# Hybrid HGRN and differential-attention layer for a prompt with paged decode

A Trainium2 kernel in Tile, and a series of changes to it. Each change is traced through the code, then its result is given.

The kernel normalises and transposes the tokens and splits inputs and weights into high and low F32R parts. It then streams the input and output projections through TensorE, one group of weight rows per slot of the main loop. When a projection block ends, `block_done` spawns generators for attention, HGRN and decode, which `step_threads` resumes by slot numbers and flags. Decode reads 16 key pages and 16 value pages per sample on the sync queue. VectorE forms the scores in `page_step`, and TensorE applies the weights in `value_step`. `Clock` models time only to choose the order in which the code issues work. The last loop chains each engine's instructions in that order, and pool slots and tracked dependencies do the rest.

## The inputs

The reference program's inputs, by name, type and shape:

~~~text
x_prompt: float32 [1, 512, 2048]
x_sample: float32 [8, 1, 2048]
cache_k: float32 [1, 160, 128, 8, 128]
cache_v: float32 [1, 160, 128, 8, 128]
state_hgrn: float32 [1, 8, 8, 128, 128]
page_table: int32 [8, 16]
meta_tokens: float32 [16, 2048]
rel_bias: float32 [32, 8]
hgrn_lb: float32 [2, 1024]
norm_g: float32 [1, 2048]
w_in: float32 [1, 2048, 8192]
hgrn_norm_g: float32 [1, 128]
diff_norm_g: float32 [1, 128]
diff_lambda: float32 [1, 4, 64]
w_out: float32 [1, 2048, 2048]
final_norm_g: float32 [2048]
~~~

## The kernel

This version passes the check below. Parts that the changes do not touch are left out, as marked.

~~~python
import math
from contextlib import ExitStack
import numpy as np
import concourse.bass as bass
import concourse.tile as tile
from concourse import mybir
from concourse._compat import with_exitstack
F32 = mybir.dt.float32
F32R = mybir.dt.float32r
U32 = mybir.dt.uint32
I32 = mybir.dt.int32
AF = mybir.ActivationFunctionType
ALU = mybir.AluOpType
AX = mybir.AxisListType
P = 128
D = 2048
KC = D // P
SEQ = 512
NS = 8
NM = 16
CK = NM + SEQ + NS
CQ = SEQ + NS
S0 = SEQ
K0 = NM + SEQ
NKEY = NM + SEQ
H = 8
NPG = 16
NPHYS = 160
CHUNK = 64
EPS = 1e-6
NEG = -1e30
LAM_INIT = 0.8 - 0.6 * math.exp(-0.3 * 0)
W = 656
def rel_bucket(n):
    n = np.maximum(n, 0)
    nl = np.maximum(n, 16).astype(np.float32)
    large = 16 + (np.log(nl / np.float32(16)) / np.float32(math.log(128 / 16)) * np.float32(16)).astype(np.int32)
    return np.where(n < 16, n, np.minimum(large, 31))
# ... lines 39 to 56 left out
OF = W
NOH = W + 3 * P
class Clock:
    LATENCY = 0.07
    def __init__(self):
        self.now = dict.fromkeys(("pe", "dve", "act", "pool", "dma"), 0.0)
        self.written, self.read = {}, {}
        self.rings = {}
        self.held = [(0.0, 0.0)]
        self.pool_held = 0.0
    def __getitem__(self, e):
        return self.now[e]
    def tile(self, t, tag, bufs):
        ring = self.rings.setdefault(tag, [])
        name = t.tensor.name
        if len(ring) == bufs:
            old = ring.pop(0)
            self.read[name] = max(self.read.get(old, (0.0, ""))[0], self.written.get(old, (0.0, ""))[0]), ""
        ring.append(name)
        return t
    def port(self, t):
        for a, b in self.held:
            if a <= t < b:
                t = b
        return t
    def issue(self, e, cost, outs, ins, latency=0.08, shared=False):
        start = self.now[e]
        for table, aps in ((self.written, ins + outs), (self.read, outs)):
# ... lines 85 to 100 left out
        end += latency
        for ap in ins:
            n = ap.tensor.name
            self.read[n] = max(self.read.get(n, (0.0, "")), (end, e))
        for ap in outs:
            self.written[ap.tensor.name] = end, e
    def arrive(self, ap, mb):
        start = max(self.now["dma"], self.now["pe"], self.now["dve"])
        self.now["dma"] = start + mb * 3.0
        self.written[ap.tensor.name] = self.now["dma"] + 2.0, "dma"
class Counted:
    def __init__(self, eng, clock, name):
        self.eng, self.clock, self.name = eng, clock, name
    def __getattr__(self, op):
        f = getattr(self.eng, op)
        def call(*a, **k):
            r = f(*a, **k)
            aps = [x for x in a if hasattr(x, "free_size")]
            outs = [x for x in (k.get("out"), k.get("accum_out")) if x is not None]
            if "out" not in k:
                outs.append(aps.pop(0))
            ins = aps + [x for n, x in k.items() if hasattr(x, "free_size") and n not in ("out", "accum_out")]
            n = max(ins[0].free_size(), 1) if op == "tensor_reduce" else (outs[-1] if "out" not in k else outs[0]).free_size()
            late, shared = 0.08, False
            from_psum = any(in_psum(x) for x in ins + outs)
            wide = [x for x in ins if x.free_size() > 1 and not in_psum(x)]
            if self.name == "pe":
                late = 0.165
                if op == "transpose":
                    t = 0.11
                elif ap_dtype(ins[0]) == F32R:
                    t = max(0.11, n / 2400 + 0.0115)
                else:
                    t = 2 * max(0.118, n / 1200 + min(ins[0].free_size(), P) / 1200)
                    if ins[0].partition_size() == 64:
                        t /= 2
                    if ins[0].free_size() == 32:
                        t /= 4
            elif self.name == "dve":
                two = op in ("scalar_tensor_tensor", "tensor_tensor_reduce")
                one = op in ("tensor_scalar", "tensor_copy") and not from_psum
                t = (0.13 if two or op == "tensor_scalar" else 0.075) + n / (1920 if one else 960) * (2 if op == "tensor_tensor_scan" else 1)
                if op == "tensor_tensor_reduce":
                    t += 0.13
                shared = len(wide) >= 2 or one and n > 64
            elif self.name == "act":
                t = n / 1200 + (0.055 if from_psum else 0.095) + (0.09 if hasattr(k.get("scale"), "free_size") or k.get("accum_out") is not None else 0)
            else:
                t = 0.07 + n / 430
            self.clock.issue(self.name, t, outs, ins, late, shared)
            return r
        return call
def in_psum(ap):
    return ap.space == bass.MemoryType.PSUM
def ap_dtype(ap):
    return ap.dtype
@with_exitstack
def layer_kernel(ctx: ExitStack, tc: tile.TileContext, A):
    nc = tc.nc
    PSUM = bass.MemoryType.PSUM
    cp = ctx.enter_context(tc.tile_pool(name="const", bufs=1))
    big = ctx.enter_context(tc.tile_pool(name="big", bufs=1))
    wp = ctx.enter_context(tc.tile_pool(name="wp", bufs=2))
    mp = ctx.enter_context(tc.tile_pool(name="mp", bufs=1))
    sm = ctx.enter_context(tc.tile_pool(name="sm", bufs=2))
    psd = ctx.enter_context(tc.tile_pool(name="psd", bufs=3, space=PSUM))
    pst = ctx.enter_context(tc.tile_pool(name="pst", bufs=2, space=PSUM))
    pss = ctx.enter_context(tc.tile_pool(name="pss", bufs=2, space=PSUM))
    psv = ctx.enter_context(tc.tile_pool(name="psv", bufs=1, space=PSUM))
    dr = ctx.enter_context(tc.tile_pool(name="dr", bufs=1, space=bass.MemoryType.DRAM))
    clock = Clock()
    V, G, T = Counted(nc.vector, clock, "dve"), Counted(nc.gpsimd, clock, "pool"), Counted(nc.tensor, clock, "pe")
    load, store = nc.sync.dma_start, nc.scalar.dma_start
    EXPLN = "natural_log_exp_and_others"
    table = [None]
    def expln():
        if table[0] != EXPLN:
            nc.scalar.preload_act_table_set(EXPLN)
            table[0] = EXPLN
            clock.now["act"] += 1.3
    class Act(Counted):
        def activation(self, out, in_, func, **k):
            if func in (AF.Exp, AF.Ln):
                expln()
            elif func in (AF.Silu, AF.Sigmoid):
                if table[0] != func:
                    clock.now["act"] += 1.3
                table[0] = func
            return Counted.__getattr__(self, "activation")(out, in_, func, **k)
    S = Act(nc.scalar, clock, "act")
    expln()
    def tp(name):
        return clock.tile(pst.tile([P, 512], F32, name=name, tag="tp"), "tp", 2)
    def sc(name):
        return clock.tile(pss.tile([P, 512], F32, name=name, tag="sc"), "sc", 2)
    pre = ctx.enter_context(ExitStack())
    hw = pre.enter_context(tc.tile_pool(name="pre", bufs=1))
    ident = cp.tile([P, P], F32, name="ident")
# ... lines 199 to 201 left out
    def load_x(j):
        xs[j] = hw.tile([P, D], F32, name=f"x{j}", tag=f"L{j % 4}")
        load(out=xs[j], in_=A["x_prompt"][0, j * P:(j + 1) * P, :])
    grow = hw.tile([1, D], F32, name="grow", tag="grow")
    store(out=grow, in_=A["norm_g"])
    rowg = hw.tile([KC, P], F32, name="rowg", tag="rowg")
    store(out=rowg, in_=A["norm_g"][0].rearrange("(k p) -> k p", p=P))
    xs4 = hw.tile([NM + NS, D], F32, name="x4", tag="L3")
# ... lines 210 to 214 left out
    ones = cp.tile([P, P], F32, name="ones")
    G.memset(ones, 1.0)
    eps = cp.tile([P, 1], F32, name="eps")
    G.memset(eps, EPS)
    gB = hw.tile([P, D], F32, name="gB", tag="gB")
    warm = psv.tile([P, 512], F32, name="warm", tag="pv")
    def keep_warm(n):
        for _ in range(n):
            T.matmul(warm[:, :P], ones, ones, start=True, stop=True)
    GK = 4
    NKB, NPB = 3, 2
    NG = KC // GK
    LEAD = 3
    def win(o):
        return A["w_in"][0, :, o * P:(o + 1) * P]
    HQ, HF, HI, HG, AQ, AK, AV, AG = (8 * i for i in range(8))
    blocks = []
    MID = NM + SEQ // 2
# ... lines 233 to 247 left out
    NIN = len(blocks)
    LASTP = ((0, 256), (256, CQ))
    for n in range(KC):
        blocks.append((f"o{n}", A["w_out"][0, :, n * P:(n + 1) * P], ((0, 256), (256, CQ)) if n < KC - 1 else LASTP))
    NB = len(blocks)
    raws, parts, psums = {}, {}, {}
    def load_raw(i):
        b, z = divmod(i, 2)
        if b < NB:
            raws[i] = wp.tile([P, KC // 2, P], F32, name="raw", tag="raw", bufs=3)
            clock.arrive(raws[i], 0.5)
            (store if i > 2 else load)(out=raws[i], in_=blocks[b][1][z * D // 2:(z + 1) * D // 2, :].rearrange("(k p) n -> p k n", p=P))
    def split(u):
# ... lines 261 to 265 left out
        hi = clock.tile(wp.tile([P, GK, P], F32R, name="hi", tag="hi", bufs=4), "hi", 4)
        lo = clock.tile(wp.tile([P, GK, P], F32R, name="lo", tag="lo", bufs=4), "lo", 4)
# ... lines 268 to 272 left out
    def group(u, mh, ml, only=None):
# ... lines 274 to 276 left out
        if b not in psums:
            psums[b] = [clock.tile(psd.tile([P, c1 - c0], F32, name="ps", tag="ps"), "ps", 3) for c0, c1 in halves]
# ... lines 279 to 290 left out
    xh = [big.tile([P, GK, CK], F32R, name=f"xh{g}", tag=f"xh{g}") for g in range(NG)]
    xl = [big.tile([P, GK, CK], F32R, name=f"xl{g}", tag=f"xl{g}") for g in range(NG)]
    junk = mp.tile([P, D], mybir.dt.bfloat16, name="junk", tag="aq")
    turn = [0]
    stats = {}
    def norm_stat(j):
        n = xn[j]
        ss = stats[j] = sm.tile([P, 1], F32, name="ss", bufs=5)
        S.activation(junk[:n], xs[j][:n], AF.Square, accum_out=ss[:n])
        S.activation(ss[:n], ss[:n], AF.Ln, scale=1.0 / D, bias=eps[:n])
        S.activation(ss[:n], ss[:n], AF.Exp, scale=-0.5)
    def norm_scale(j, q):
        cs = slice(q * 512, (q + 1) * 512)
        V.scalar_tensor_tensor(xs[j][:, cs], xs[j][:, cs], stats[j], gB[:, cs], op0=ALU.mult, op1=ALU.mult)
    def to_columns(j, g):
        turn[0] += 1
        t = (tp if turn[0] % 2 else sc)("t_x")
        for kk in range(GK):
            T.transpose(t[:, kk * P:(kk + 1) * P], xs[j][:, (g * GK + kk) * P:(g * GK + kk + 1) * P], ident)
        t3 = t.rearrange("p (k c) -> p k c", c=P)
        cs = slice(NM + j * P, NM + (j + 1) * P)
        S.copy(xh[g][:, :, cs], t3)
        V.tensor_tensor(xl[g][:, :, cs], t3, xh[g][:, :, cs].bitcast(F32), op=ALU.subtract)
# ... lines 314 to 324 left out
    tg = psd.tile([P, 512], F32, name="t_gx", tag="ps")
    T.transpose(tg[:, 0:KC], rowg, ident[:KC, :KC])
    gx = hw.tile([P, KC], F32, name="gx", tag="gx")
# ... lines 328 to 330 left out
    t = psd.tile([P, 512], F32, name="t_xs", tag="ps")
# ... lines 332 to 343 left out
    x24 = hw.tile([P, KC, 24], F32, name="x24", tag="x24")
    V.tensor_tensor(x24, t[:, :KC * 24].rearrange("p (k c) -> p k c", c=24), gx.unsqueeze(2).to_broadcast([P, KC, 24]), op=ALU.mult)
    def small_columns(g):
        for c0, c1, s0, s1 in ((0, NM, 0, NM), (K0, CK, NM, NM + NS)):
            xv = x24[:, g * GK:(g + 1) * GK, s0:s1]
            G.tensor_copy(xh[g][:, :, c0:c1], xv)
            G.tensor_tensor(xl[g][:, :, c0:c1], xv, xh[g][:, :, c0:c1].bitcast(F32), op=ALU.subtract)
# ... lines 351 to 395 left out
    rows = hw.tile([18, P], F32, name="rows", tag="rows")
# ... lines 397 to 399 left out
    oh = hw.tile([33, NOH], F32, name="oh", tag="oh")
    load(out=oh, in_=A["oh"])
    relb = hw.tile([33, H], F32, name="relb", tag="relb")
    V.memset(relb[32:33, :], NEG)
    load(out=relb[0:32, :], in_=A["rel_bias"])
    dl = hw.tile([P, 256], F32, name="dl", tag="dl")
    load(out=dl, in_=A["diff_lambda"].rearrange("a b c -> a (b c)").to_broadcast([P, 256]))
    ptab = cp.tile([1, P], I32, name="ptab")
    load(out=ptab, in_=A["page_table"].rearrange("(o s) p -> o (s p)", o=1))
    cst = cp.tile([P, P + CK], F32, name="cst")
# ... lines 410 to 412 left out
    dp = hw.tile([P, 2, 64], F32, name="dp", tag="dp")
    dlv = dl.rearrange("p (a b c) -> p a b c", a=2, b=2)
    nlam = cp.tile([P, 1], F32, name="nlam")
    lb = cp.tile([P, H], F32, name="lb")
    lb1 = cp.tile([P, H], F32, name="lb1")
    bm = cp.tile([P, 3, H], F32, name="bm")
    bdec = cp.tile([P, NPG, 2 * H], F32, name="bdec")
    b_far, b_near, b_new = bm[:, 0, :], bm[:, 1, :], bm[:, 2, :]
    rowd = dr.tile([H, W], F32, name="rowd")
    skew = dr.tile([H, P * W], F32, name="skew")
    gat = cp.tile([P, 1], F32, name="gat")
    cols = cp.tile([P, 18], F32, name="cols")
    ghg = cols[:, 16:17]
    def small_constants():
# ... lines 427 to 431 left out
        dsum = sm.tile([P, 2], F32, name="dsum", bufs=1)
        V.tensor_reduce(dsum, dp, axis=AX.X, op=ALU.add)
        lbm = sm.tile([P, H], F32, name="lbm", bufs=1)
        lbe = sm.tile([P, 2, H], F32, name="lbe", bufs=1)
# ... lines 436 to 441 left out
        brow = hw.tile([H, W], F32, name="brow", tag="brow")
# ... lines 443 to 469 left out
    KA = 3
    aq = mp.tile([P, H, CQ], F32, name="aq")
    ak = [None] * H
    hgm = [None] * H
    akS = cp.tile([P, NS, H], F32, name="akS")
    avS = cp.tile([P, NS, H], F32, name="avS")
    oSa = cp.tile([P, NS, H], F32, name="oSa")
    oSh = cp.tile([P, H, NS], F32, name="oSh")
    wnew = cp.tile([P, NS, H], F32, name="wnew")
    snew = cp.tile([P, NS, H, 2], F32, name="snew")
    gSh = cp.tile([P, H, NS], F32, name="gSh")
    gSa = cp.tile([P, H, NS], F32, name="gSa")
    amask = [cp.tile([P, P], F32, name=f"am{i}") for i in range(2)]
    ktail = [cp.tile([P, 2 * NM], F32, name=f"kt{i}") for i in range(2)]
    for a in amask + ktail:
        G.memset(a, 0.0)
    slot = [0]
    flags = {}
    threads = []
    pages = []
    def flag(name):
        flags[name] = slot[0]
    def spawn(gen, *after, first=False):
        threads.insert(0 if first else len(threads), [gen, list(after), 0])
    def step_threads():
        ran = False
        for th in list(threads):
            if th[2] > slot[0] or any(flags.get(f, slot[0]) >= slot[0] for f in th[1]):
                continue
            ran = True
            try:
                w = next(th[0])
                th[2] = slot[0] + (w if isinstance(w, int) else 1)
                th[1] = [] if w is None or isinstance(w, int) else [w] if isinstance(w, str) else list(w)
            except StopIteration:
                threads.remove(th)
        return ran
    LATE, SOON = (3.0, 1.5, 4.0, 4.0), 0.0
    def fill():
        ph = 0 if "av0" not in flags else 1 if "attn7" not in flags else 2 if "hgrn7" not in flags else 3
        while clock["dve"] < clock["pe"] + LATE[ph]:
            i = done[0]
            if i < len(kloaded) and any(clock.written[t.tensor.name][0] > clock["pe"] + SOON for t in (kloaded[i], qbs[ksteps[i][0]])):
                break
            if not page_step():
                break
    def later(slots, **k):
        def gen():
            yield slots
            store(**k)
        spawn(gen())
    qd = dr.tile([NS, H * P], F32, name="qd")
    hvd = [dr.tile([NS, P], F32, name=f"hvd{h}") for h in range(H)]
    ck = A["cache_k"][0].rearrange("g t h d -> g t (h d)")
    cv = A["cache_v"][0].rearrange("g t h d -> g t (h d)")
    scs, qbs, ws, accs = {}, {}, {}, {}
    VB = 2
    NVB = NPG // VB
    ksteps = [(s, g) for s in range(NS) for g in range(NPG)]
    vsteps = [(s, n) for s in range(NS) for n in range(NVB)]
    kloaded, vloaded = [], []
    done, vdone = [0], [0]
    def load_page(src, i, tag, bufs):
        t = pg.tile([P, H * P], F32, name="pgt", tag=tag, bufs=bufs)
        r = nc.sync.value_load(ptab[0:1, i:i + 1], min_val=0, max_val=NPHYS - 1)
        load(out=t, in_=src[bass.ds(r, 1), :, :].rearrange("o t c -> (o t) c"))
        clock.arrive(t, 0.5)
        return t
    def load_keys(upto):
        while len(kloaded) < min(upto, len(ksteps)):
            kloaded.append(load_page(ck, len(kloaded), "kp", NKB))
    def load_values():
        n = len(vloaded)
        if n < len(vsteps):
            s, m = vsteps[n]
            vloaded.append([load_page(cv, s * NPG + m * VB + i, "pg", NPB) for i in range(VB)])
    half = [0]
    def load_q(s):
        if s < NS:
            qbs[s] = pg.tile([P, H * P], F32, name="qb", tag="qb")
            clock.arrive(qbs[s], 0.5)
            load(out=qbs[s], in_=qd[s:s + 1, :].to_broadcast([P, H * P]))
    def page_step():
        i = done[0]
        if i >= len(ksteps):
            return False
        s, g = ksteps[i]
        z = half[0]
        if z == 0:
            if flags.get("q", slot[0]) >= slot[0] or g == 0 and (s >= 2 and f"w{s - 2}" not in flags or s >= KA and f"pv{s - KA}" not in flags):
                return False
            load_keys(i + 1)
            if g == 0:
                scs[s] = sm.tile([P, NPG + 1, 2 * H], F32, name="scd", bufs=2)
        pt = kloaded[i]
        if z == 0:
            V.tensor_tensor(pt, pt, qbs[s], op=ALU.mult)
        else:
            V.tensor_reduce(scs[s][:, g, :], pt.rearrange("p (a d) -> p a d", d=64), axis=AX.X, op=ALU.add)
        half[0] = 1 - z
        if z:
            if g == NPG - 1:
                load_q(s + 1)
                spawn(softmax_dec(s), "snew", *([f"w{s - 1}"] if s else []))
            done[0] += 1
            load_keys(i + 1 + NKB)
        return True
    def value_step(landed=True):
        n = vdone[0]
        if n >= len(vsteps) or n >= len(vloaded):
            return
        s, m = vsteps[n]
        if flags.get(f"w{s}", slot[0]) >= slot[0] or m == 0 and s and flags.get(f"pv{s - 1}", slot[0]) >= slot[0]:
            return
        if landed and any(clock.written[t.tensor.name][0] > clock["pe"] for t in vloaded[n]):
            return
        po = tp("t_pv")
        wb = [ws[s][:, m * VB + i:m * VB + i + 32 // H, :].rearrange("p g h -> p (g h)") for i in range(VB)]
        for r in range(VB // 2):
            for j in range(4):
                i = 2 * r + j // 2
                T.matmul(po[32 * j:32 * j + 32, :], wb[i], vloaded[n][i][:, j % 2 * 512:(j % 2 + 1) * 512],
                         start=r == 0, stop=r == VB // 2 - 1)
        if m == 0:
            accs[s] = pg.tile([P, 512], F32, name="acc", tag="acc")
            V.tensor_copy(accs[s], po)
        else:
            V.tensor_tensor(accs[s], accs[s], po, op=ALU.add)
        vdone[0] += 1
        load_values()
        if m == NVB - 1:
            spawn(pv_end(s))
    def softmax_dec(s):
        sco = scs[s]
        scp = sco[:, 0:NPG, :]
        V.tensor_tensor(scp, scp, bdec, op=ALU.add)
        V.tensor_copy(sco[:, NPG, :], snew[:, s].rearrange("p h c -> p (h c)"))
        mx = sm.tile([P, 2 * H], F32, name="mx", bufs=1)
        V.tensor_reduce(mx, sco.rearrange("p g a -> p a g"), axis=AX.X, op=ALU.max)
        yield 2
        t = tp("t_mx")
        T.transpose(t[:2 * H, :P], mx, ident)
        m16 = sm.tile([2 * H, 1], F32, name="m16", bufs=1)
        V.tensor_reduce(m16, t[:2 * H, :P], axis=AX.X, op=ALU.max)
        yield 2
        t2 = tp("t_mb")
        T.matmul(t2[:, :2 * H], m16.to_broadcast([2 * H, P]), ident[:2 * H, :2 * H], start=True, stop=True)
        V.tensor_tensor(sco, sco, t2[:, :2 * H].unsqueeze(1).to_broadcast([P, NPG + 1, 2 * H]), op=ALU.subtract)
        yield
        S.activation(sco, sco, AF.Exp)
        yield
        rs = sm.tile([P, 2 * H], F32, name="rs", bufs=1)
        V.tensor_reduce(rs, scp.rearrange("p g a -> p a g"), axis=AX.X, op=ALU.add)
        yield 2
        t3 = tp("t_sum")
        T.matmul(t3[:, :2 * H], ones, rs, start=True, stop=True)
        cf = sm.tile([P, 2 * H], F32, name="cf", bufs=1)
        V.tensor_tensor(cf, t3[:, :2 * H], sco[:, NPG, :], op=ALU.add)
        V.reciprocal(cf, cf)
        c1 = cf.rearrange("p (h c) -> p h c", c=2)[:, :, 1]
        V.tensor_scalar(c1, c1, nlam, None, op0=ALU.mult)
        V.tensor_tensor(sco, sco, cf.unsqueeze(1).to_broadcast([P, NPG + 1, 2 * H]), op=ALU.mult)
        w = sm.tile([P, NPG + 32 // H - 1, H], F32, name="wd", bufs=KA)
        G.memset(w[:, NPG:, :], 0.0)
        scv = sco.rearrange("p g (h c) -> p g h c", c=2)
        V.tensor_tensor(w[:, 0:NPG, :], scv[:, 0:NPG, :, 0], scv[:, 0:NPG, :, 1], op=ALU.add)
        V.tensor_tensor(wnew[:, s, :], scv[:, NPG, :, 0], scv[:, NPG, :, 1], op=ALU.add)
        ws[s] = w
        flag(f"w{s}")
    def pv_end(s):
        yield
        t = tp("t_o")
        for c in range(4):
            T.transpose(t[:, c * P:(c + 1) * P], accs[s][:, c * P:(c + 1) * P], ident)
        parts_ = [bass.AP(tensor=t.tensor, offset=t.offset + o, ap=[list(t.ap[0]), [36, 2], [P + 1, 4]]) for o in (0, 64)]
        V.tensor_copy(oSa[:, s, :].rearrange("p (a c) -> p a c", c=4), parts_[0])
        V.tensor_tensor(oSa[:, s, :].rearrange("p (a c) -> p a c", c=4), oSa[:, s, :].rearrange("p (a c) -> p a c", c=4), parts_[1], op=ALU.add)
        flag(f"pv{s}")
    def decode_q():
        for b in range(2):
            qs = hw.tile([NS, 512], F32, name="qs", tag="t3", bufs=2)
# ... lines 651 to 655 left out
        load_q(0)
        load_keys(NKB)
        load_values()
        flag("q")
        yield
    def decode_snew():
        pr = sm.tile([P, NS, H], F32, name="pr", tag="pr", bufs=1)
        G.tensor_tensor(pr, aq[:, :, S0:S0 + NS].rearrange("p h s -> p s h"), akS, op=ALU.mult)
        yield
        for c in range(2):
            cs = slice(c * 64, (c + 1) * 64)
            t = tp("t_sn")
            T.matmul(t[:, :NS * H], ones[cs, :], pr[cs].rearrange("p s h -> p (s h)"), start=True, stop=True)
            V.tensor_tensor(snew[:, :, :, c], b_new.unsqueeze(1).to_broadcast([P, NS, H]),
                            t[:, :NS * H].rearrange("p (s h) -> p s h", h=H), op=ALU.subtract)
        flag("snew")
        yield
    def to_tok(src, h, name, tag, dst, dst_s):
# ... lines 674 to 678 left out
        tok = hw.tile([P, 5, P], F32, name=name, tag=tag, bufs=2)
# ... lines 680 to 685 left out
    def k_out(h):
        to_tok(ak[h], h, "ktok", "t5", A["k_prompt"], A["k_sample"])
        yield
    def norm_chain(o, n, g, name, sq=None):
        if sq is None:
            sq = hw.tile([P, 512], F32, name="sq", tag="t6")[:, :n]
        S.activation(sq, o, AF.Square)
        yield
        t = tp("t_" + name)
        T.matmul(t[:, :n], ones, sq, start=True, stop=True)
        S.activation(sq, t[:, :n], AF.Ln, scale=1.0 / P, bias=eps)
        S.activation(sq, sq, AF.Exp, scale=-0.5)
        yield
        fill()
        V.scalar_tensor_tensor(o, o, g, sq, op0=ALU.mult, op1=ALU.mult)
    avs = {}
    def attn_head(h):
        av = avs[h]
        strip = hw.tile([P, 528], F32, name="strip", tag="t1", bufs=2)
# ... lines 705 to 712 left out
        heads[h] = dict(h=h, strip=strip, vtok=vtok, nm=sm.tile([P, 3, 4], F32, name="nm"),
                        s1=sm.tile([P, 4, 2], F32, name="s1"))
# ... lines 715 to 717 left out
    def attn():
        live = {}
        for n in range(4 * H + 4):
            h, j = divmod(n, 4)
            if n < 4 * H and j == 0:
                if f"head{h}" not in flags or flags[f"head{h}"] >= slot[0]:
                    yield f"head{h}"
                head = heads[h]
            i4, i3, i2, i1 = (live.get(n - d) for d in (4, 3, 2, 1))
            if i4:
                a, jj = i4["head"], i4["j"]
                o = psv.tile([P, 512], F32, name="o", tag="pv")
                for i in range(jj + 1):
                    T.matmul(o[:, :P], a["vtok"][:, i, :], i4["wT"][:, i * P:(i + 1) * P], start=i == 0, stop=False)
                T.matmul(o[:, :P], a["vtok"][0:NM, jj + 1, :], i4["wmT"], start=False, stop=True)
                S.copy(aq[:, a["h"], jj * P:(jj + 1) * P], o[:, :P])
                if jj == 3:
                    flag(f"attn{a['h']}")
                    spawn(norm_chain(aq[:, a["h"], 0:SEQ], SEQ, gat, "ra"), f"attn{a['h']}")
                del live[n - 4]
            if i3:
                a, jj = i3["head"], i3["j"]
                L2 = (jj + 1) * P
                t = tp("t_w")
                for i in range(jj + 1):
                    T.transpose(t[:, i * P:(i + 1) * P], i3["p"][0][:, i * P:(i + 1) * P], ident)
                t2, c2 = (t, L2) if jj < 3 else (tp("t_w2"), 0)
                T.transpose(t2[:NM, c2:c2 + P], i3["p"][0][:, L2:L2 + NM], ident)
                i3["wT"] = hw.tile([P, 512], F32, name="wT", tag="t4", bufs=2)
                S.copy(i3["wT"][:, :L2], t[:, :L2])
                i3["wmT"] = sm.tile([NM, P], F32, name="wmT", tag="wmT")
                S.copy(i3["wmT"], t2[:NM, c2:c2 + P])
            if i1:
                a, L1 = i1["head"], (i1["j"] + 1) * P + NM
                for c in range(2):
                    S.activation(i1["p"][c][:, :L1], i1["p"][c][:, :L1], AF.Exp, bias=a["nm"][:, c, i1["j"]:i1["j"] + 1], scale=-1.0,
                                 accum_out=a["s1"][:, i1["j"], c:c + 1])
            if n < 4 * H:
                L = (j + 1) * P + NM
# ... lines 757 to 767 left out
            if i2:
# ... lines 769 to 771 left out
                r = sm.tile([P, 2], F32, name="r")
                V.reciprocal(r, a["s1"][:, jj, :])
                V.tensor_scalar(r[:, 1:2], r[:, 1:2], nlam, None, op0=ALU.mult)
                S.activation(p1[:, :L1], p1[:, :L1], AF.Copy, scale=r[:, 1:2])
# ... lines 776 to 778 left out
            if n < 4 * H:
                a = head
                x0 = 384 - j * P
                for c in range(2):
                    p = hw.tile([P, NKEY], F32, name=f"p{c}", tag=f"t{2 + c}", bufs=3 - c)
# ... lines 784 to 793 left out
    def tl(n, tag, bufs):
        return hw.tile([P, CK], F32, name=n, tag=tag, bufs=bufs)
    def hgrn(h):
# ... lines 797 to 816 left out
        t = sc("t_hv")
        T.transpose(t[:NS, 0:P], v[:, K0:CK], ident)
        T.transpose(t[:NM, P:2 * P], v[:, 0:NM], ident)
        vt = tp("t_hvt")
        for j in range(4):
            T.transpose(vt[:, j * P:(j + 1) * P], v[:, NM + j * P:NM + (j + 1) * P], ident)
        hv8 = sm.tile([NS, P], F32, name="hv8", tag="wmT")
        S.copy(hv8, t[:NS, 0:P])
        store(out=hvd[h], in_=hv8)
        vkm = sm.tile([NM, 2, P], F32, name="vkm", bufs=1)
        S.copy(vkm[:, 0, :], t[:NM, P:2 * P])
        vtok = hw.tile([P, 4, P], F32, name="hvtok", tag="t5", bufs=2)
        S.copy(vtok.rearrange("p j d -> p (j d)"), vt)
        yield
        sd = pg.tile([P, NS, P], F32, name="sd", tag="sd")
        clock.arrive(sd, 0.5)
        load(out=sd, in_=A["state_hgrn"][0, :, h].rearrange("s k v -> k s v"))
        vb = pg.tile([P, NS, P], F32, name="vb", tag="vb")
        clock.arrive(vb, 0.5)
        load(out=vb, in_=hvd[h].rearrange("(o s) d -> o s d", o=1).to_broadcast([P, NS, P]))
        kt = tp("t_hkt")
# ... lines 838 to 841 left out
        S.copy(vkm[:, 1, :], t[:NM, 0:P])
        ktok = hw.tile([P, 4, P], F32, name="hktok", tag="t4", bufs=2)
        S.copy(ktok.rearrange("p j d -> p (j d)"), kt)
        yield
        t = sc("t_s0")
        T.matmul(t[:, 0:P], vkm[:, 1, :], vkm[:, 0, :], start=True, stop=True)
        st = sm.tile([P, P], F32, name="st", tag="st", bufs=4)
        S.copy(st, t[:, 0:P])
        yield f"hq{h}"
        qe = qes[h]
        o = mp.tile([P, CQ], F32, name="hgm", tag=f"ak{h}")
        hgm[h] = o
        decay = [(sd, eb, i) for i in range(NS)] + [(vb, kx, i) for i in range(NS)]
        prev = None
        for j in range(5):
            if prev:
                am, s0, s1, jj = prev
                op = psv.tile([P, 512], F32, name="ho", tag="pv")
                T.matmul(op[:, :P], vtok[:, jj, :], am, start=True, stop=False)
                q0 = jj * P
                T.matmul(op[:, 0:CHUNK], s0, qe[:, q0:q0 + CHUNK], start=False, stop=False)
                T.matmul(op[:, CHUNK:P], s1, qe[:, q0 + CHUNK:q0 + P], start=False, stop=True)
            if j < 4:
                ks, cs = slice(NM + j * P, NM + (j + 1) * P), slice(j * P, (j + 1) * P)
# ... lines 866 to 871 left out
            prev = None
            if j < 4:
                am = amask[j % 2]
                V.copy_predicated(am, pairm, ap[:, :P])
                q0 = NM + j * P
                s0 = st
                s1 = sm.tile([P, P], F32, name="st", tag="st", bufs=4)
                V.scalar_tensor_tensor(s1, s0, eb[:, q0 + CHUNK - 1:q0 + CHUNK], u0[:, :P], op0=ALU.mult, op1=ALU.add)
                st = sm.tile([P, P], F32, name="st", tag="st", bufs=4)
                V.scalar_tensor_tensor(st, s1, eb[:, q0 + P - 1:q0 + P], u1[:, :P], op0=ALU.mult, op1=ALU.add)
                prev = (am, s0, s1, j)
            for x, y, i in decay[6 * j:6 * j + 6]:
                S.activation(x[:, i, :], x[:, i, :], AF.Copy, scale=y[:, K0 + i:K0 + i + 1])
            if j == 2:
                G.tensor_tensor(sd, sd, vb, op=ALU.add)
            if j == 4:
                later(2, out=A["s_prompt"][0, 0, h], in_=st)
                later(2, out=A["s_sample"][0, :, h].rearrange("s k v -> k s v"), in_=sd)
                t = tp("t_os")
# ... lines 891 to 897 left out
    def evac(ps, dst, name):
        for (c0, c1), p in zip(blocks[bidx[name]][2], ps):
            o_ = 0 if dst.free_size() == CK else NM
            S.activation(dst[:, c0 - o_:c1 - o_], p, AF.Copy, scale=-0.125 if name[:2] == "aq" else 1.0)
    bidx = {b[0]: i for i, b in enumerate(blocks)}
    def block_done(name, ps):
        kind, h = name[:2], int(name[2:]) if name[0] != "o" else 0
        flag(name)
        if kind == "aq":
            evac(ps, aq[:, h, :], name)
            if h == H - 1:
                spawn(decode_q(), name)
        elif kind == "ak":
            ak[h] = mp.tile([P, CK], F32, name=f"ak{h}", tag=f"ak{h}")
            evac(ps, ak[h], name)
            G.tensor_copy(akS[:, :, h], ak[h][:, K0:CK])
            spawn(k_out(h), name)
            if h == H - 1:
                spawn(decode_snew(), name)
        elif kind == "av":
            avs[h] = hw.tile([P, CK], F32, name="av", tag="t0", bufs=1)
# ... lines 919 to 931 left out
        elif kind == "hq":
            qe = qes[h] = hw.tile([P, CQ], F32, name="qe", tag="t3", bufs=2)
# ... lines 934 to 938 left out
        elif kind in ("hg", "ag"):
            g = hw.tile([P, CQ], F32, name="gate", tag="t3", bufs=2)
# ... lines 941 to 947 left out
            else:
                spawn(gate(g, mix, gs[:, h, :]), name)
        else:
            out_block(int(name[1:]), ps)
    def gate(g, mix, gs, last=False):
        e = V if last else G
        e.tensor_tensor(mix[:, 0:SEQ], mix[:, 0:SEQ], g[:, 0:SEQ], op=ALU.mult)
        e.tensor_copy(gs, g[:, S0:CQ])
        yield
    mh, ml = [None] * NG, [None] * NG
    def mixed(k):
        return hgm[k] if k < H else aq[:, k - H, :]
    def mix_split(k, c0, c1):
        g, kk = divmod(k, GK)
        if mh[g] is None:
            mh[g] = big.tile([P, GK, CQ], F32R, name=f"mh{g}", tag=f"xh{g}")
            ml[g] = big.tile([P, GK, CQ], F32R, name=f"ml{g}", tag=f"xl{g}")
        hi, lo = mh[g][:, kk, c0:c1], ml[g][:, kk, c0:c1]
        S.copy(hi, mixed(k)[:, c0:c1])
        V.tensor_tensor(lo, mixed(k)[:, c0:c1], hi.bitcast(F32), op=ALU.subtract)
    def decode_norm(k0):
        o, g, gs = (oSh.rearrange("p h s -> p (h s)"), ghg, gSh) if k0 == 0 else (oSa.rearrange("p s h -> p (s h)"), gat, gSa)
        if k0:
            V.tensor_tensor(wnew, wnew, avS, op=ALU.mult)
            V.tensor_tensor(oSa, oSa, wnew, op=ALU.add)
        sq = sm.tile([P, NS * H], F32, name="sqs", tag="pr", bufs=1)
        yield from norm_chain(o, NS * H, g, "rs", sq)
        flag(f"dnorm{k0}")
    def decode_mix(gg):
        k0 = gg * GK % H
        gs, ov = (gSh, oSh) if gg < 2 else (gSa, oSa.rearrange("p s h -> p h s"))
        gv = gs[:, k0:k0 + GK, :]
        V.tensor_tensor(gv, gv, ov[:, k0:k0 + GK, :], op=ALU.mult)
        V.tensor_copy(mh[gg][:, :, S0:CQ], gv)
        V.tensor_tensor(ml[gg][:, :, S0:CQ], gv, mh[gg][:, :, S0:CQ].bitcast(F32), op=ALU.subtract)
    NQ = 4
    QW = D // NQ
    xr, xsm, stat = {}, {}, {}
    def out_load(q):
        xr[q] = hw.tile([P, 4, QW], F32, name=f"xr{q}", tag=f"xr{q}")
        load(out=xr[q], in_=A["x_prompt"][0, :, q * QW:(q + 1) * QW].rearrange("(j p) d -> p j d", p=P))
        xsm[q] = hw.tile([NS, QW], F32, name=f"xsm{q}", tag=f"xsm{q}")
        load(out=xsm[q], in_=A["x_sample"][:, 0, q * QW:(q + 1) * QW])
    def out_block(n, ps):
        y = hw.tile([P, CQ], F32, name="y", tag="y", bufs=2)
        S.copy(y[:, 0:256], ps[0])
        S.copy(y[:, 256:CQ], ps[1])
        spawn(out_tok(n, y), f"o{n}")
    def squares(q, j0, j1, s):
        for j in range(j0, j1):
            square(xr[q][:, j, :], P, stat[0][:, j, q:q + 1], j % 2)
        if s:
            square(xsm[q], NS, stat[0][:NS, 4, q:q + 1], True)
    def square(x, n, out, on_act):
        if on_act:
            junk = sc("junk")
            S.activation(junk[:n, :QW], x, AF.Square, accum_out=out)
        else:
            V.tensor_tensor_reduce(vjunk[:n], x, x, 1.0, 0.0, op0=ALU.mult, op1=ALU.add, accum_out=out)
    def add_res(n, y, j0, j1, s):
        q, c = divmod(n, KC // NQ)
        cs = slice(c * P, (c + 1) * P)
        t = tp("t_y")
        for j in range(j0, j1):
            T.transpose(t[:, j * P:(j + 1) * P], y[:, j * P:(j + 1) * P], ident)
        xc = xr[q][:, j0:j1, cs]
        V.tensor_tensor(xc, xc, t[:, j0 * P:j1 * P].rearrange("p (j d) -> p j d", d=P), op=ALU.add)
        if s:
            t = tp("t_ys")
            T.transpose(t[:NS, :P], y[:, S0:CQ], ident)
            V.tensor_tensor(xsm[q][:, cs], xsm[q][:, cs], t[:NS, :P], op=ALU.add)
    def out_tok(n, y):
        q, c = divmod(n, KC // NQ)
        add_res(n, y, 0, 4, True)
        if c == KC // NQ - 1:
            yield
            squares(q, 0, 4, True)
            yield
            gq = gfin[:, q * QW:(q + 1) * QW]
            G.tensor_tensor(xr[q], xr[q], gq.unsqueeze(1).to_broadcast([P, 4, QW]), op=ALU.mult)
            G.tensor_tensor(xsm[q], xsm[q], gq[:NS], op=ALU.mult)
        yield
    def out_last(z, ps):
# ... lines 1031 to 1034 left out
        if z == 0:
            stat["y"] = hw.tile([P, CQ], F32, name="y", tag="y", bufs=2)
            stat["r"] = sm.tile([P, 5], F32, name="rfin", bufs=1)
# ... lines 1038 to 1072 left out
    for u in range(NG, (NB - 1) * NG):
        slot[0] += 1
        b, g = divmod(u, NG)
        if b == 5 and g == 0:
# ... lines 1077 to 1079 left out
            pg = mid.enter_context(tc.tile_pool(name="pg", bufs=1))
            hw = mid.enter_context(tc.tile_pool(name="hw", bufs=1))
# ... lines 1082 to 1087 left out
        if b == NIN and g == 0:
            mid.close()
            hw = ctx.enter_context(tc.tile_pool(name="epi", bufs=1))
            gfin = hw.tile([P, D], F32, name="gfin")
            store(out=gfin, in_=A["final_norm_g"].rearrange("(o d) -> o d", o=1).to_broadcast([P, D]))
            stat[0] = sm.tile([P, 5, NQ], F32, name="stat", bufs=1)
            out_load(0)
            vjunk = hw.tile([P, QW], F32, name="vjunk")
# ... lines 1096 to 1125 left out
    for ins in list(nc.cur_bb.bb.instructions):
        e = ins.engine
        if e in last:
            tc.add_manual_dep(ins, last[e].name, mybir.DependencyInfo(mybir.DependencyClass.NoSync, mybir.DependencyReason.DATA),
                              reason="order of issue")
        last[e] = ins
_INS = ["x_prompt", "x_sample", "cache_k", "cache_v", "state_hgrn", "page_table", "meta_tokens", "rel_bias",
        "hgrn_lb", "norm_g", "w_in", "hgrn_norm_g", "diff_norm_g", "diff_lambda", "w_out", "final_norm_g"]
_OUTS = [("y_prompt", (1, SEQ, D)), ("y_sample", (NS, 1, D)), ("k_prompt", (1, 1, NM + SEQ, H, P)),
         ("v_prompt", (1, 1, NM + SEQ, H, P)), ("s_prompt", (1, 1, H, P, P)), ("k_sample", (1, NS, 1, H, P)),
         ("v_sample", (1, NS, 1, H, P)), ("s_sample", (1, NS, H, P, P))]
def kernel(**inputs):
# ... lines 1138 to 1143 left out
    for n, a in given.items():
        arrays[f"in_{n}"] = a
        aps[n] = nc.dram_tensor(f"in_{n}", a.shape, mybir.dt.from_np(a.dtype), kind="ExternalInput").ap()
    for n, shape in _OUTS:
        aps[n] = nc.dram_tensor(f"out_{n}", shape, F32, kind="ExternalOutput").ap()
# ... lines 1149 to 1153 left out
~~~

## The check

Each version is built for the chip and then run in the instruction-level simulator with its race detector on. The run must end, and the outputs must be finite and agree with the reference within bounds. A version can fail by a data race (a PSUM bank conflict among them), a semaphore race, a deadlock, NaN or inf, wrong values, a read of memory that it has not written, or a refusal by the build. The simulator fills memory that was never written with NaN and refuses most reads of bytes that still belong to an earlier tile. Tile gives a tile its slot at its first write; tiles of one tag take their slots in the order in which the code first writes them, while other ready work may be reordered; a deadlock over slots is found when the kernel is built.

## Change 1, to the kernel above

This one passes the check and is taken as given; some later changes start from it.

~~~diff
--- before.py
+++ after.py
@@ -222,7 +222,7 @@
         for _ in range(n):
             T.matmul(warm[:, :P], ones, ones, start=True, stop=True)
     GK = 4
-    NKB, NPB = 3, 2
+    NKB, NPB = 2, 2
     NG = KC // GK
     LEAD = 3
     def win(o):
@@ -556,11 +556,11 @@
         s, g = ksteps[i]
         z = half[0]
         if z == 0:
-            if flags.get("q", slot[0]) >= slot[0] or g == 0 and (s >= 2 and f"w{s - 2}" not in flags or s >= KA and f"pv{s - KA}" not in flags):
+            if flags.get("q", slot[0]) >= slot[0] or g == 0 and s >= KA and f"pv{s - KA}" not in flags:
                 return False
             load_keys(i + 1)
             if g == 0:
-                scs[s] = sm.tile([P, NPG + 1, 2 * H], F32, name="scd", bufs=2)
+                scs[s] = sm.tile([P, NPG + 1, 2 * H], F32, name="scd", bufs=KA)
         pt = kloaded[i]
         if z == 0:
             V.tensor_tensor(pt, pt, qbs[s], op=ALU.mult)
@@ -596,7 +596,10 @@
         else:
             V.tensor_tensor(accs[s], accs[s], po, op=ALU.add)
         vdone[0] += 1
-        load_values()
+        def more():
+            yield 2
+            load_values()
+        spawn(more())
         if m == NVB - 1:
             spawn(pv_end(s))
     def softmax_dec(s):
@@ -659,7 +662,7 @@
         flag("q")
         yield
     def decode_snew():
-        pr = sm.tile([P, NS, H], F32, name="pr", tag="pr", bufs=1)
+        pr = sm.tile([P, NS, H], F32, name="pr", bufs=1)
         G.tensor_tensor(pr, aq[:, :, S0:S0 + NS].rearrange("p h s -> p s h"), akS, op=ALU.mult)
         yield
         for c in range(2):
@@ -745,7 +748,7 @@
                 T.transpose(t2[:NM, c2:c2 + P], i3["p"][0][:, L2:L2 + NM], ident)
                 i3["wT"] = hw.tile([P, 512], F32, name="wT", tag="t4", bufs=2)
                 S.copy(i3["wT"][:, :L2], t[:, :L2])
-                i3["wmT"] = sm.tile([NM, P], F32, name="wmT", tag="wmT")
+                i3["wmT"] = sm.tile([NM, P], F32, name="wmT")
                 S.copy(i3["wmT"], t2[:NM, c2:c2 + P])
             if i1:
                 a, L1 = i1["head"], (i1["j"] + 1) * P + NM
@@ -820,7 +823,7 @@
         vt = tp("t_hvt")
         for j in range(4):
             T.transpose(vt[:, j * P:(j + 1) * P], v[:, NM + j * P:NM + (j + 1) * P], ident)
-        hv8 = sm.tile([NS, P], F32, name="hv8", tag="wmT")
+        hv8 = sm.tile([NS, P], F32, name="hv8", bufs=1)
         S.copy(hv8, t[:NS, 0:P])
         store(out=hvd[h], in_=hv8)
         vkm = sm.tile([NM, 2, P], F32, name="vkm", bufs=1)
@@ -845,7 +848,7 @@
         yield
         t = sc("t_s0")
         T.matmul(t[:, 0:P], vkm[:, 1, :], vkm[:, 0, :], start=True, stop=True)
-        st = sm.tile([P, P], F32, name="st", tag="st", bufs=4)
+        st = sm.tile([P, P], F32, name="st", tag="st", bufs=5)
         S.copy(st, t[:, 0:P])
         yield f"hq{h}"
         qe = qes[h]
@@ -875,9 +878,9 @@
                 V.copy_predicated(am, pairm, ap[:, :P])
                 q0 = NM + j * P
                 s0 = st
-                s1 = sm.tile([P, P], F32, name="st", tag="st", bufs=4)
+                s1 = sm.tile([P, P], F32, name="st", tag="st", bufs=5)
                 V.scalar_tensor_tensor(s1, s0, eb[:, q0 + CHUNK - 1:q0 + CHUNK], u0[:, :P], op0=ALU.mult, op1=ALU.add)
-                st = sm.tile([P, P], F32, name="st", tag="st", bufs=4)
+                st = sm.tile([P, P], F32, name="st", tag="st", bufs=5)
                 V.scalar_tensor_tensor(st, s1, eb[:, q0 + P - 1:q0 + P], u1[:, :P], op0=ALU.mult, op1=ALU.add)
                 prev = (am, s0, s1, j)
             for x, y, i in decay[6 * j:6 * j + 6]:
@@ -970,7 +973,7 @@
         if k0:
             V.tensor_tensor(wnew, wnew, avS, op=ALU.mult)
             V.tensor_tensor(oSa, oSa, wnew, op=ALU.add)
-        sq = sm.tile([P, NS * H], F32, name="sqs", tag="pr", bufs=1)
+        sq = sm.tile([P, NS * H], F32, name="sqs", bufs=1)
         yield from norm_chain(o, NS * H, g, "rs", sq)
         flag(f"dnorm{k0}")
     def decode_mix(gg):
~~~

## Change 2, on top of change 1

~~~diff
--- before.py
+++ after.py
@@ -132,10 +132,8 @@
                     t = max(0.11, n / 2400 + 0.0115)
                 else:
                     t = 2 * max(0.118, n / 1200 + min(ins[0].free_size(), P) / 1200)
-                    if ins[0].partition_size() == 64:
+                    if ins[0].partition_size() <= 64:
                         t /= 2
-                    if ins[0].free_size() == 32:
-                        t /= 4
             elif self.name == "dve":
                 two = op in ("scalar_tensor_tensor", "tensor_tensor_reduce")
                 one = op in ("tensor_scalar", "tensor_copy") and not from_psum
@@ -596,10 +594,7 @@
         else:
             V.tensor_tensor(accs[s], accs[s], po, op=ALU.add)
         vdone[0] += 1
-        def more():
-            yield 2
-            load_values()
-        spawn(more())
+        load_values()
         if m == NVB - 1:
             spawn(pv_end(s))
     def softmax_dec(s):
@@ -662,7 +657,7 @@
         flag("q")
         yield
     def decode_snew():
-        pr = sm.tile([P, NS, H], F32, name="pr", bufs=1)
+        pr = sm.tile([P, NS, H], F32, name="pr", tag="pr", bufs=1)
         G.tensor_tensor(pr, aq[:, :, S0:S0 + NS].rearrange("p h s -> p s h"), akS, op=ALU.mult)
         yield
         for c in range(2):
~~~

The change charges half cost in the `Clock` model to matmuls of at most 64 partitions, drops its 32-column discount, calls `load_values()` directly in `value_step`, and names the `pr` tag explicitly. Two things are to be checked: whether each value-page load waits only for matmuls already issued on its `pg` slot, and whether the flags alone keep the order safe when the modelled times move.

Step n of `value_step` reads `vloaded[n]`, two pages in the two `pg` slots (`VB = 2`, `NPB = 2`). Its loop issues four matmuls, two per page, and only then come `vdone[0] += 1` and `load_values()`. `decode_q` made entry 0, so `len(vloaded)` is n + 1 at that point. The two new loads take the slots of step n's pages, and wait for those four matmuls and for nothing written later.

A value matmul has a first input of 128 partitions and 32 columns, so its modelled cost goes from 0.227 to 0.907. Outside `Clock`, the printed code tests modelled time only in `fill` and in the `landed` test. The slot guards read no time. `page_step` asks for `pv{s - KA}` before a fourth `scd` or `wd`, and `load_keys(i + 1 + NKB)` follows page i's reduce. `accs[s]` waits for `pv{s - 1}`, and `softmax_dec(s)` waits for `w{s - 1}` before it reuses `mx`, `m16`, `rs` and `cf`. In every order these allow, a slot's users precede its next writer.

The tile `pr` already had its name as its tag, with `bufs=1`.

Verdict: it passes the check.

Result: the version passed the check.

## Change 3, on top of change 2

~~~diff
--- before.py
+++ after.py
@@ -743,7 +743,7 @@
                 T.transpose(t2[:NM, c2:c2 + P], i3["p"][0][:, L2:L2 + NM], ident)
                 i3["wT"] = hw.tile([P, 512], F32, name="wT", tag="t4", bufs=2)
                 S.copy(i3["wT"][:, :L2], t[:, :L2])
-                i3["wmT"] = sm.tile([NM, P], F32, name="wmT")
+                i3["wmT"] = sm.tile([NM, P], F32, name="wmT", tag="wmT")
                 S.copy(i3["wmT"], t2[:NM, c2:c2 + P])
             if i1:
                 a, L1 = i1["head"], (i1["j"] + 1) * P + NM
@@ -843,7 +843,7 @@
         yield
         t = sc("t_s0")
         T.matmul(t[:, 0:P], vkm[:, 1, :], vkm[:, 0, :], start=True, stop=True)
-        st = sm.tile([P, P], F32, name="st", tag="st", bufs=5)
+        st = sm.tile([P, P], F32, name="st", tag="st", bufs=4)
         S.copy(st, t[:, 0:P])
         yield f"hq{h}"
         qe = qes[h]
@@ -873,9 +873,9 @@
                 V.copy_predicated(am, pairm, ap[:, :P])
                 q0 = NM + j * P
                 s0 = st
-                s1 = sm.tile([P, P], F32, name="st", tag="st", bufs=5)
+                s1 = sm.tile([P, P], F32, name="st", tag="st", bufs=4)
                 V.scalar_tensor_tensor(s1, s0, eb[:, q0 + CHUNK - 1:q0 + CHUNK], u0[:, :P], op0=ALU.mult, op1=ALU.add)
-                st = sm.tile([P, P], F32, name="st", tag="st", bufs=5)
+                st = sm.tile([P, P], F32, name="st", tag="st", bufs=4)
                 V.scalar_tensor_tensor(st, s1, eb[:, q0 + P - 1:q0 + P], u1[:, :P], op0=ALU.mult, op1=ALU.add)
                 prev = (am, s0, s1, j)
             for x, y, i in decay[6 * j:6 * j + 6]:
@@ -968,7 +968,7 @@
         if k0:
             V.tensor_tensor(wnew, wnew, avS, op=ALU.mult)
             V.tensor_tensor(oSa, oSa, wnew, op=ALU.add)
-        sq = sm.tile([P, NS * H], F32, name="sqs", bufs=1)
+        sq = sm.tile([P, NS * H], F32, name="sqs", tag="pr", bufs=1)
         yield from norm_chain(o, NS * H, g, "rs", sq)
         flag(f"dnorm{k0}")
     def decode_mix(gg):
~~~

The change returns `st` to four buffers and names the tags `wmT` and `pr` explicitly for the tiles `wmT` and `sqs`. Two things are to be checked: whether the delayed store of a head's final `st` is issued before the fourth following `st` tile is first written, and whether every reader of `pr` is issued before `sqs` is first written in that single slot.

All three `st` calls now say `bufs=4`. In iteration j the matmuls on the previous `s0` and `s1` are issued before the new `s1` is first written. An iteration therefore holds three tiles: `s0`, `s1` and the new `st`. The fourth slot is left for the finished head's last `st`. When the next head writes its fourth tile, the first two already have all their readers issued, so a slot comes free even with the old `st` held. The kernel above also runs with four. The store from `later(2, ...)` counts slots only, and needs only the VectorE write issued earlier.

`decode_snew` writes `pr`, yields once, and issues both matmuls that read it before `flag("snew")`. `sqs` has the same 256 bytes and `bufs=1`. The norm over `oSa` follows every `softmax_dec`, each of which waits for `snew`. The HGRN norm follows `hgrn(7)`, whose `hgm` takes the one slot of `ak7`, and the `ak7` block spawned `decode_snew`. The readers of `pr` come first, as in the kernel above, where `sqs` shares `pr` in the same way.

`wmT` keeps its name as tag with two buffers, and `attn` issues the matmul on the old one before copying the next.

Verdict: it passes the check.

Result: the version passed the check.

## Change 4, on top of change 1

This one passes the check and is taken as given; later changes start from it.

~~~diff
--- before.py
+++ after.py
@@ -132,10 +132,8 @@
                     t = max(0.11, n / 2400 + 0.0115)
                 else:
                     t = 2 * max(0.118, n / 1200 + min(ins[0].free_size(), P) / 1200)
-                    if ins[0].partition_size() == 64:
+                    if ins[0].partition_size() <= 64:
                         t /= 2
-                    if ins[0].free_size() == 32:
-                        t /= 4
             elif self.name == "dve":
                 two = op in ("scalar_tensor_tensor", "tensor_tensor_reduce")
                 one = op in ("tensor_scalar", "tensor_copy") and not from_psum
~~~

## Change 5, on top of change 4

~~~diff
--- before.py
+++ after.py
@@ -507,7 +507,7 @@
         ph = 0 if "av0" not in flags else 1 if "attn7" not in flags else 2 if "hgrn7" not in flags else 3
         while clock["dve"] < clock["pe"] + LATE[ph]:
             i = done[0]
-            if i < len(kloaded) and any(clock.written[t.tensor.name][0] > clock["pe"] + SOON for t in (kloaded[i], qbs[ksteps[i][0]])):
+            if i < len(kloaded) and clock.written[kloaded[i].tensor.name][0] > clock["pe"] + SOON:
                 break
             if not page_step():
                 break
@@ -521,7 +521,7 @@
     ck = A["cache_k"][0].rearrange("g t h d -> g t (h d)")
     cv = A["cache_v"][0].rearrange("g t h d -> g t (h d)")
     scs, qbs, ws, accs = {}, {}, {}, {}
-    VB = 2
+    VB = 4
     NVB = NPG // VB
     ksteps = [(s, g) for s in range(NS) for g in range(NPG)]
     vsteps = [(s, n) for s in range(NS) for n in range(NVB)]
~~~

The change raises `VB` from 2 to 4 value pages per step and makes `fill` test only the key page's modelled arrival, no longer that of `qbs`. Two things are to be checked: whether the multiply in `page_step` still waits for its `qb` load, and whether the four loads of one `load_values()` call can get `NPB` slots without holding up key loads that `w{s}` needs.

`load_q` writes `qbs[s]` and `V.tensor_tensor(pt, pt, qbs[s], op=ALU.mult)` reads it, which is a tracked read after write. The test dropped from `fill` compared modelled times only. The multiply still waits for its load.

In `decode_q` the sync queue receives key pages 0 and 1 from `load_keys(NKB)`, and then `load_values()`, which now issues four loads under tag `pg` with `NPB` = 2. Value pages 0 and 1 take both slots. The load of value page 2 needs one of them, and each is released only by the matmuls of the first `value_step`. Those matmuls read `ws[0]`, which `softmax_dec(0)` writes after all 16 key pages of sample 0 have been reduced.

Key page 2 is loaded by `load_keys(i + 1 + NKB)` in `page_step` for page 0, so its load is written after those four. The closing loop chains sync instructions in that order. Value page 2 waits for the matmul, the matmul for `w0`, `w0` for key page 2, and key page 2 for value page 2's place in the queue. The circle is closed and no slot is freed.

Verdict: it deadlocks.

Result: the version deadlocked.

~~~text
DeadlockException: Deadlock detected!
Tile pgt_1502 (needed by I-1512, InstDMACopy from kernel.py::533) is waiting for a slot of tag 'pg' of pool 'pg' (bufs=2); all of that tag's slots are held by pgt_1480, pgt_1491.
Tile raw_1852 (needed by I-1853, InstDMACopy from kernel.py::257) is waiting for a slot of tag 'raw' (without tag= or offset=, a tile's tag is its name) of pool 'wp' (bufs=3); all of that tag's slots are held by raw_1588, raw_1690, raw_1749.
If the tiles on a line above must be live at the same time, raise bufs= for their tag or give some of them another tag.
  line 1150, in kernel: with tile.TileContext(nc) as tc:
~~~
